# A change to a kernel

A Trainium2 kernel in raw Bass. Each change is traced through the code before it is run; then its result is given, and at the end why.

## The inputs

From the reference program:

~~~python
D_MODEL = 1024
BATCH = 1
SEQ = 1024
DEPTH = 1
PLE_DIM = 256
EPS = 1e-6
GLA_HEADS = 4
GLA_DK = 64
GLA_DV = 128
GLA_RANK = 16
GLA_TAU = 16.0
GLA_CHUNK = 64
GLA_WIDTH = GLA_HEADS * GLA_DV
NSA_HEADS = 8
NSA_KV_HEADS = 2
NSA_GROUP = NSA_HEADS // NSA_KV_HEADS
NSA_DH = 64
NSA_WIDTH = NSA_HEADS * NSA_DH
NSA_KVW = NSA_KV_HEADS * NSA_DH
CMP_LEN = 32
CMP_STRIDE = 16
CMP_HIDDEN = 2 * NSA_DH
SLC_BLOCK = 64
SLC_TOPN = 16
WINDOW = 512
Q_BLOCK = 128
N_BRANCH = 3
ROPE_THETA = 500000.0
ROPE_DIM = NSA_DH // 4
MIX_WIDTH = GLA_WIDTH + NSA_WIDTH
SPLIT_SIZES = [
    GLA_HEADS * GLA_DK,
    GLA_HEADS * GLA_DK,
    GLA_WIDTH,
    GLA_RANK,
    GLA_WIDTH,
    NSA_WIDTH,
    NSA_KVW, NSA_KVW,
    NSA_KVW, NSA_KVW,
    NSA_KVW, NSA_KVW,
    NSA_HEADS * N_BRANCH,
    NSA_WIDTH,
]
IN_WIDTH = int(sum(SPLIT_SIZES))
SPLIT_POINTS = [int(v) for v in np.cumsum(SPLIT_SIZES)[:-1]]
kernel_name = "hymba_gla_nsa_sandwich_ple"
_drawn_inputs = setup_inputs
def setup_inputs(seed: int = 0) -> dict:
    key = jax.random.key(seed)
    ks = jax.random.split(key, 24)
    f32 = jnp.float32
    def nrm(k, shape, scale):
        return jax.random.normal(k, shape, f32) * scale
    def gain(k, shape):
        return 1.0 + 0.01 * jax.random.normal(k, shape, f32)
    L = DEPTH
    return {
        "x": nrm(ks[0], (BATCH, SEQ, D_MODEL), 1.0),
        "p": nrm(ks[1], (DEPTH, BATCH, SEQ, PLE_DIM), 1.0),
        "pre_norm": gain(ks[2], (L, D_MODEL)),
        "w_in": nrm(ks[3], (L, D_MODEL, IN_WIDTH), D_MODEL ** -0.5),
        "gla_a_up": nrm(ks[4], (L, GLA_RANK, GLA_HEADS * GLA_DK), GLA_RANK ** -0.5),
        "gla_a_bias": nrm(ks[5], (L, GLA_HEADS * GLA_DK), 0.1),
        "gla_out_norm": gain(ks[6], (L, GLA_DV)),
        "cmp_pos_k": nrm(ks[7], (L, CMP_LEN, NSA_DH), 0.02),
        "cmp_w1_k": nrm(ks[8], (L, CMP_LEN * NSA_DH, CMP_HIDDEN), (CMP_LEN * NSA_DH) ** -0.5),
        "cmp_w2_k": nrm(ks[9], (L, CMP_HIDDEN, NSA_DH), CMP_HIDDEN ** -0.5),
        "cmp_pos_v": nrm(ks[10], (L, CMP_LEN, NSA_DH), 0.02),
        "cmp_w1_v": nrm(ks[11], (L, CMP_LEN * NSA_DH, CMP_HIDDEN), (CMP_LEN * NSA_DH) ** -0.5),
        "cmp_w2_v": nrm(ks[12], (L, CMP_HIDDEN, NSA_DH), CMP_HIDDEN ** -0.5),
        "w_out": nrm(ks[13], (L, MIX_WIDTH, D_MODEL), MIX_WIDTH ** -0.5),
        "post_norm": gain(ks[14], (L, D_MODEL)),
        "ple_proj": nrm(ks[15], (L, PLE_DIM, D_MODEL), PLE_DIM ** -0.5),
        "ple_gate": nrm(ks[16], (L, D_MODEL, D_MODEL), D_MODEL ** -0.5),
        "ple_norm": gain(ks[17], (L, D_MODEL)),
    }
def setup_inputs(seed=0):
    import zlib
    import numpy as np
    out = dict(_drawn_inputs(seed))
    spreads = {}
    factors = {'pre_norm': 4.432,
     'gla_out_norm': 46.924,
     'cmp_pos_k': 90.107,
     'cmp_pos_v': 157.159,
     'post_norm': 124.55,
     'ple_norm': 200.0,
     'gla_a_bias': 2.776}
    for name, (base, spread) in spreads.items():
        noise = np.random.default_rng([zlib.crc32(name.encode()), seed]).standard_normal(out[name].shape)
        drawn = base * np.exp(spread * noise) if base else spread * noise
        out[name] = __import__('jax').numpy.asarray(drawn.astype(out[name].dtype))
    for name, factor in factors.items():
        out[name] = (out[name] * factor).astype(out[name].dtype)
    return out
~~~

## The kernel

This version passes the check below. Parts that the changes do not touch are left out, as marked.

~~~python
from contextlib import ExitStack
import numpy as np
import concourse.bass as bass
from concourse import mybir
F32 = mybir.dt.float32
F32R = mybir.dt.float32r
BF16 = mybir.dt.bfloat16
U16 = mybir.dt.uint16
# ... lines 9 to 14 stand in the diff
KD = DM // P
EPS = 1e-6
GH, GDK, GDV, RANK = 4, 64, 128, 16
NH, NKV, DH = 8, 2, 64
GRP = NH // NKV
CLEN, CSTR = 32, 16
NCMP = (SEQ - CLEN) // CSTR + 1
CROWS = SEQ // CSTR + NCMP
WINDOW = 512
WT = WINDOW // P + 1
# ... lines 25 to 33 left out
M_WIN, M_CMP = SEQ, SEQ + WT * P
M_END = M_CMP + NCMP + 7 * 8 + 1
def shape_constants():
# ... lines 37 to 53 left out
    low = 0xF14A
# ... lines 55 to 72 left out
def build_program(nc, a):
    chunks = chunk_plan()
    cidx = {c[0]: i for i, c in enumerate(chunks)}
    piece0 = [sum(c[2] for c in chunks[:i]) for i in range(len(chunks) + 1)]
# ... lines 77 to 85 left out
    def sb(name, shape, dt, at):
        return nc.alloc_sbuf_tensor_at(name, shape, dt, offset=at)
# ... lines 88 to 92 left out
    R6 = region(32)
# ... lines 94 to 116 left out
    def sm(name, shape, dt=F32, size=4):
        n = size
        for s in shape[1:]:
            n *= s
        at = small[0]
        small[0] += (n + 31) // 32 * 32
        assert small[0] <= R8 + int(7.9 * 1024)
        return sb(name, shape, dt, at)
    CT = sm("consts", [P, C_END])
    gpre = sm("pre_gain", [P, KD])
    st = sm("stats", [P, 3, 8])
    st2 = sm("stats_gated", [P, 3, 8])
    GT = sm("gates", [P, NT, NH, 3])
    VC = sm("vc_hi_lo", [P, NKV, P], F32R)
    KCN = sm("kc_tok", [P, NKV, DH])
# ... lines 132 to 137 stand in the diff
    HC = sb("cmp_h", [P, 2, P], F32, R6 + 16384)
    HCT = sb("cmp_hT", [P, 2, 128], F32, R6 + 17408)
    SC = sb("cmp_sig", [P, 2, P], F32, R6 + 18432)
    GAU = sb("gla_a_up", [P, 256], F32, R4 + 20480)
    GGN = sb("gla_gain", [P, GDV], F32, R4 + 21504)
    GBI = sb("gla_bias", [P, 2], F32, R4 + 22016)
    GLS = sb("gla_softplus", [P, 2, SEQ], F32, R6)
# ... lines 145 to 159 left out
    QS = sb("qT_hi_lo", [P, NH, SEQ], F32R, R1)
    K1 = sb("kT_hi_hi", [P, 4, SEQ], F32R, R1 + 32768)
    K2 = sb("kT_lo_lo", [P, 4, SEQ], F32R, R1 + 49152)
    PSL = sb("p_slc", [P, 2, GRP, SEQ], F32, R3)
    PWN = sb("p_win", [P, 2, GRP, WT * P], F32, R4)
# ... lines 165 to 172 stand in the diff
    MGh = sb("mix_glaT_hi", [P, 4, SEQ], F32R, R1)
    MGl = sb("mix_glaT_lo", [P, 4, SEQ], F32R, R1 + 16384)
    MNh = sb("mix_nsaT_hi", [P, 4, SEQ], F32R, R6)
    MNl = sb("mix_nsaT_lo", [P, 4, SEQ], F32R, R6 + 16384)
    H = sb("h_tok", [P, NT, DM], F32, R1 + 32768)
# ... lines 178 to 190 left out
    PSUM = ctx.enter_context(nc.psum_tensor("psum", [P, 8, 512], F32))
    def bank(i):
        return PSUM[:, i, :]
    def sem(name):
        return ctx.enter_context(nc.semaphore(name))
# ... lines 196 to 231 left out
    s_mk = sem("masks_in")
# ... lines 233 to 259 left out
    s_gend = sem("gla_end")
    s_qtr = sem("qk_turned")
    s_qhi = sem("qk_hi")
    s_qlo = sem("qk_lo")
    s_qk = sem("scores")
# ... lines 265 to 270 stand in the diff
    s_pt = sem("probs_turned")
    s_phi = sem("pT_hi_made")
    s_plo = sem("pT_lo_made")
    s_pv = sem("pv_done")
    s_ob = sem("o_half_copied")
# ... lines 276 to 317 left out
    def wait_read(eng, c, b):
        eng.wait_ge(s_eva if reader(c, b) == "A" else s_evd, read_count[c, b])
    def wait_chunk_read(eng, c):
        last = {reader(c, b): b for b in range(chunks[c][3])}
        for b in last.values():
            wait_read(eng, c, b)
# ... lines 324 to 332 left out
    def wait_used(eng, i):
        c, k = piece[i]
        if k < final_piece(c):
            eng.wait_ge(s_wused, used_count[i])
        elif k == chunks[c][2] - 1:
            eng.wait_ge(s_bank, bank0[c + 1])
        else:
            eng.wait_ge(s_bank, bank0[c] + 4)
# ... lines 341 to 356 left out
    EARLY = 4
    TRING, ORING = 2, 2
    steps = [(kv, qt, br) for kv in range(NKV) for qt in qorder[kv] for br in range(3)]
    def span(qt, br):
        if br == 0:
            return 0, NCMP
        n = qt + 1 if br == 1 else min(qt + 1, WT)
        return (qt + 1 - n) * P, n * P
    units = []
    first_unit = []
    for s, (kv, qt, br) in enumerate(steps):
# ... lines 368 to 374 stand in the diff
        + [(kind, h, 1) for hs in ((0, 1), (2, 3)) for kind in "qk" for h in (hs if kind == "q" else (hs[0] // 2, hs[0] // 2 + 2))]
    first_half = 9
    stack_bank = [4, 5, 0, 2, 4, 5, 4, 5, 4] + [1, 3] * 4
    gate_bank = {"nzA": (1, 3, 0, 2), "nzB": (1, 3, 6, 7)}
    def buffer_free(s):
        if s < 6:
            return 0
        late = EARLY <= s // 3 < EARLY + 2 and s % 3 == 1
        return first_unit[s - 5 + late]
    def stacks_needed(step):
        kv, qt, br = step
        if qt >= NT // 2:
            return len(stacks)
        last = [("q", 2 * kv + 1, 0), ("c", 0, 0) if br == 0 else ("k", (br - 1) * NKV + kv, 0)]
        return max(stacks.index(x) for x in last) + 1
    def attention_timeline():
        ops, after = {}, {}
# ... lines 392 to 404 left out
        for u, (kind, _, half) in enumerate(stacks):
            before = [v for v in range(u) if stack_bank[v] == stack_bank[u]]
            ops["stack_turn", u] = "P", {"q": 450, "k": 1130, "c": 450}[kind], 0
            after["stack_turn", u] = [("stack_lo", v) for v in before[-1:]] \
                + [("gate_mm", KD - 1), ("gate_mul", u % 2)] * half
            ops["stack_hi", u] = "A", {"q": 1220, "k": 500, "c": 280}[kind], 0
            after["stack_hi", u] = [("stack_turn", u)]
            ops["stack_lo", u] = "V", {"q": 1420, "k": 600, "c": 280}[kind], 0
# ... lines 413 to 436 stand in the diff
            after["low", u] = [("high", u)]
            ops["values", u] = "P", 430, s
            after["values", u] = [("low", u), ("output", j - ORING), ("gate_mul", 3)]
        for j in range(2 * NT):
            ops["half", j] = "A", 600, 3 * j + 2
# ... lines 442 to 449 stand in the diff
        while len(line) < len(ops):
            best = None
            for rank, kind in enumerate(kinds):
                if not queue[kind]:
                    continue
                op = kind, queue[kind][0]
                deps = [d for d in after[op] if d in ops]
                if any(d not in end for d in deps):
                    continue
                eng, dur, s = ops[op]
# ... lines 460 to 464 left out
            eng, dur, _ = ops[op]
# ... lines 466 to 469 left out
    timeline = attention_timeline()
    scaled = {"V": s_normd, "A": s_norma, "P": s_norm}
    def probs(s):
        kv, qt, br = steps[s]
        if br == 2 and s // 3 < EARLY:
            return PSL[:, (s // 3) % 2, :, 512:1024]
        return (PCM, PSL, PWN)[br][:, (s // 3) % 2]
    def spread(copy, b):
        n, half = divmod(b - 2, 2)
        ps, t0 = bank(b), half * 512
        for kv in range(NKV):
# ... lines 481 to 487 left out
    def _(sp):
# ... lines 489 to 527 left out
        for i in range(piece0[1], piece0[cidx["woA"]]):
# ... lines 529 to 533 left out
            if i == piece0[cidx["nzB"]] + 4:
                sp.wait_ge(s_qtr, 4)
                sp.dma_start(MK[:], a["masks"]).then_inc(s_mk, 16)
# ... lines 537 to 557 left out
    def _(pe):
        pe.wait_ge(s_const, 32)
        for half in range(2):
# ... lines 561 to 569 left out
        def project(name, tokens, ready=None, begin=0):
            c = cidx[name]
            _, moving, kt, banks, _ = chunks[c]
            cuts = [(0, 48), (48, 176), (176, 304)] if name == "ag" else \
                [(m * P, (m + 1) * P) for m in range(4)]
            for k in range(kt):
# ... lines 576 to 578 left out
                kk, col = divmod(k, 2) if name in wide else (k, 0)
                first, final = kk == 0, k >= final_piece(c)
                xh, xl = tokens(kk)
                for b in range(4 * col, 4 * col + 4) if name in wide else range(banks):
# ... lines 583 to 588 left out
                    if moving:
                        lo, hi = cuts[b if name in gate_bank else b // 2]
                        ts = slice(0, 512) if name in gate_bank else slice(b % 2 * 512, b % 2 * 512 + 512)
                        ops = ((wh[:, lo:hi], xh[:, ts]), (wh[:, lo:hi], xl[:, ts]), (wl[:, lo:hi], xh[:, ts]))
                        out = bank(gate_bank[name][b] if name in gate_bank else b)[0:hi - lo, :]
                    else:
                        t = place(c, b)[0] if name in wide else b
                        ts = slice(t * P, t * P + P)
                        ops = ((xh[:, ts], wh), (xh[:, ts], wl), (xl[:, ts], wh))
# ... lines 598 to 724 left out
        def gate_piece(k):
# ... lines 726 to 729 left out
            for b in range(4):
                if k == 0 and b < 2:
                    wait_read(pe, cidx["nzA"], b)
                elif k == 0:
                    pe.wait_ge(s_oge, gate_bank["nzB"][b] + 1)
# ... lines 735 to 742 left out
        def stack_turn(u):
            kind, h, half = stacks[u]
            before = [v for v in range(u) if stack_bank[v] == stack_bank[u]]
            if before:
                pe.wait_ge(s_qlo, before[-1] + 1)
            elif half:
                wait_read(pe, cidx["nzB"], u - first_half)
# ... lines 750 to 753 left out
            for i in range(4):
# ... lines 755 to 758 left out
                elif kind == "k":
                    for r in (slice(0, 64), slice(64, 128)):
                        mm = pe.matmul(bank(stack_bank[u])[r, i * P:(i + 1) * P], KSW[:, t, h], ident,
                                       start=True, stop=True)
            if kind == "c":
                for kv in range(NKV):
                    for r in (slice(0, 64), slice(64, 128)):
# ... lines 766 to 790 stand in the diff
            kv, qt, br = steps[s]
            if i == 0:
                for e in sorted(set(scaler[br])):
                    pe.wait_ge(scaled[e], scaled_count(e, s))
            if u >= TRING:
                pe.wait_ge(s_plo, u - TRING + 1)
            else:
                pe.wait_ge(s_qlo, first_half)
# ... lines 799 to 802 left out
            mm.then_inc(s_pt, 1)
        def values(u):
            s, i = units[u]
            kv, qt, br = steps[s]
            first = br == 0
# ... lines 808 to 811 left out
            elif first:
                wait_read(pe, cidx["nzB"], 2 + j)
            pe.wait_ge(s_plo, u + 1)
            n = NCMP if br == 0 else P
            v = VC[0:n, kv] if br == 0 else VS[:, span(qt, br)[0] // P + i, br - 1, kv]
            pe.matmul(bank(6 + j % ORING), v, PTh[0:n, u % 4], start=first, stop=False)
            pe.matmul(bank(6 + j % ORING), v, PTl[0:n, u % 4], start=False, stop=last).then_inc(s_pv, 1)
# ... lines 819 to 824 stand in the diff
                values(n)
            elif kind == "gate_mm":
                gate_piece(n)
            elif kind == "stack_turn":
                stack_turn(n)
        pe.wait_ge(s_ttr, GRP * len(steps))
        for u in range(8):
            if u == 6:
                pe.wait_ge(s_oev, 2 * NT)
            for i in range(4):
                t = 4 * (u % 2) + i
                mm = pe.transpose(bank(u)[:, i * P:(i + 1) * P], GZ[:, t, (u // 2) * P:(u // 2 + 1) * P], ident)
            mm.then_inc(s_mtr, 1)
        def mixed(k):
# ... lines 839 to 860 left out
        def turned_h(group):
            def tokens(k):
                pe.wait_ge(s_hlo, KD * group + k + 1)
# ... lines 864 to 870 left out
        project("ppA", turned_p, lambda b: pe.wait_ge(s_hlo, KD + b + 1))
# ... lines 872 to 886 left out
    def _(act):
        chain = [0]
        def link(ins):
            chain[0] += 1
            ins.then_inc(s_a, 1)
            act.wait_ge(s_a, chain[0])
# ... lines 893 to 903 left out
        for u in range(2 * KD):
# ... lines 905 to 909 left out
            act.activation(XTh[:, k, half * 512:half * 512 + 512], bank(u % 8), ACT.Copy,
                           scale=gpre[:, k:k + 1]).then_inc(s_xhi, 1)
        def read_out(c, banks=None):
            name = chunks[c][0]
            for b in banks or range(chunks[c][3]):
                ps, done = bank(b), bank0[c] + b + 1
                mine = reader(c, b) == "A"
                out = None
                if name in plain and mine:
                    act.wait_ge(s_bank, done)
                    scale = 1.0
                    if name == "gqk":
                        out = GQK[:, b // 2, b % 2 * 512:b % 2 * 512 + 512]
                        scale = GDK ** -0.5 if b < 4 else 1.0
# ... lines 924 to 970 left out
        def decay_exponents(lev):
# ... lines 972 to 974 left out
            act.activation(halves(x, z, False), halves(x, z, False), ACT.Exp, scale=1.0 / 16).then_inc(s_dec_e, 1)
        def decays_from_start():
            act.wait_ge(s_lv, 10)
            act.activation(XB[1][:], GB[:], ACT.Exp, scale=1.0 / 16).then_inc(s_dec_t, 1)
            act.activation(GBL[:], GB[:].rearrange("p c (t j) -> p c t j", j=P)[:, :, :, P - 1], ACT.Exp,
                           scale=1.0 / 16)
        def decays_to_end():
            act.wait_ge(s_ddk, 1)
            act.activation(XB[2][:], XB[2][:], ACT.Exp, scale=1.0 / 16).then_inc(s_dec_t, 1)
# ... lines 984 to 1036 left out
        def gate_sigmoid(b):
# ... lines 1038 to 1043 left out
            act.activation(SG[:, b % 2], bank(gate_bank["nzB"][b]), ACT.Sigmoid).then_inc(s_sig, 1)
        def stack_hi(u):
            kind, h, half = stacks[u]
            act.wait_ge(s_qtr, u + 1)
            cols, ps = slice(half * 512, half * 512 + 512), bank(stack_bank[u])
# ... lines 1049 to 1051 left out
            elif kind == "k":
                ins = act.activation(K1[:, h, cols], ps, ACT.Copy)
            else:
                ins = act.activation(KC1[:, :, 0:NCMP], ps[:, 0:P].rearrange("p (c j) -> p c j", c=2)[:, :, 0:NCMP],
                                     ACT.Copy)
            ins.then_inc(s_qhi, 1)
        def exponent(n):
# ... lines 1059 to 1067 stand in the diff
            act.wait_ge(s_pt, u + 1)
            if u >= 4:
                act.wait_ge(s_pv, u - 3)
            act.activation(PTh[0:n, u % 4], bank(4 + u % TRING)[0:n], ACT.Copy).then_inc(s_phi, 1)
        def output_half(j):
# ... lines 1073 to 1076 left out
        def scale_act(n):
            s, g = divmod(n, GRP)
            nk = span(*steps[s][1:])[1]
            act.wait_ge(s_rg, s + 1)
            x = probs(s)[:, g, 0:nk]
            act.activation(x, x, ACT.Copy, scale=RG[:, n:n + 1]).then_inc(s_norma, 1)
# ... lines 1083 to 1088 stand in the diff
                tile_hi(n)
            elif kind == "half":
                output_half(n)
            elif kind == "gate_hi":
                split_hi(piece0[cidx["nzB"]] + n)
            elif kind == "gate_sig":
# ... lines 1095 to 1120 left out
        def turn_h(group):
            for k in range(KD):
                act.wait_ge(s_htr, KD * group + k + 1)
# ... lines 1124 to 1146 left out
    def _(pool):
        def inverse_rms(mean_eps, out, total, n, width, done):
            pool.tensor_scalar(mean_eps, total, 1.0 / n, EPS, ALU.mult, ALU.add).then_inc(s_mean, 1)
# ... lines 1150 to 1155 left out
        for group in range(2):
            ts = slice(4 * group, 4 * group + 4)
            pool.wait_ge(s_a, sum(t < ts.stop for t in SUM_ACT))
            pool.wait_ge(s_ssq_d, sum(t < ts.stop for t in SUM_DVE))
            inverse_rms(st[:, 1, ts], st[:, 2, ts], st[:, 0, ts], DM, 4, s_rms)
        def split_lo(i):
            c, k = piece[i]
            w = chunks[c][4]
            pool.wait_ge(s_whi, i + 1)
            pool.tensor_tensor(w_lo(i)[:, 0:w], raw[:, i % RAW, 0:w],
                               w_hi(i)[:, 0:w].bitcast(F32), ALU.subtract).then_inc(s_wlo, 1)
        def decay_keys(lev):
            z, x = LEVELS[lev], XB[lev % 3]
            pool.wait_ge(s_dec_e, lev + 1)
            pool.tensor_tensor(halves(x, z, True), halves(x, z, True), halves(GQK[:, 2:4], z, True),
                               ALU.mult).then_inc(s_dec_x, 1)
        decayed = {("gv", 4): 0, ("gv", 5): 1, ("gv", 6): 2, ("kv3", 4): 3, ("kv3", 5): 4, ("kv3", 6): 5,
                   ("nq", 3): 6}
        for i in range(piece0[cidx["nzB"]] + 2):
            split_lo(i)
            c, k = piece[i]
            if (chunks[c][0], k) in decayed:
                decay_keys(decayed[chunks[c][0], k])
            if chunks[c][0] == "nzA" and k in (5, 7):
                half = (k - 5) // 2
# ... lines 1181 to 1196 stand in the diff
                                                ("pgB", st2, s_ess, 4, s_er)):
                if i == piece0[cidx[name]] + 5:
                    pool.wait_ge(total, n)
                    ts = slice(n - 4, n)
                    inverse_rms(stats[:, 1, ts], stats[:, 2, ts], stats[:, 0, ts], DM, 4, done)
        def last_rms(t):
            ts = slice(4 + t, 5 + t)
            pool.wait_ge(s_tss, t + 1)
            inverse_rms(st2[:, 1, ts], st2[:, 2, ts], st2[:, 0, ts], DM, 1, s_tr)
        def add_last(t, half, cols):
            pool.wait_ge(s_to, t + half + 1)
            pool.wait_ge(s_oh, 16 * 4)
            pool.dma_start(a["out"][0, (4 + t) * P:(5 + t) * P, cols], normed(t)[:, cols],
                           accum_op=ALU.add).then_inc(s_acc, 16)
# ... lines 1211 to 1217 left out
        for half in range(2):
            add_last(3, half, slice(512 * half, 512 * half + 512))
    @block.vector
    def _(dve):
        chain = [0]
        def link(ins):
            chain[0] += 1
            ins.then_inc(s_d, 1)
            dve.wait_ge(s_d, chain[0])
        dve.wait_ge(s_const, 32)
        def sum_squares(n):
# ... lines 1229 to 1232 left out
            dve.tensor_tensor_reduce(GV[:, 0:2].rearrange("p a b -> p (a b)"), XN[:, t], XN[:, t], 1.0, 0.0,
                                     ALU.mult, ALU.add, st[:, 0, t:t + 1]).then_inc(s_ssq_d, 1)
        def scale_x(group):
            dve.wait_ge(s_rms, group + 1)
            for t in range(4 * group, 4 * group + 4):
                dve.wait_ge(s_x[t], 16)
                dve.tensor_scalar(XN[:, t], XN[:, t], st[:, 2, t:t + 1], None, ALU.mult).then_inc(s_xn, 1)
# ... lines 1240 to 1243 left out
        for u in range(2 * KD):
# ... lines 1245 to 1249 left out
            dve.scalar_tensor_tensor(XTl[:, k, cols], bank(u % 8), gpre[:, k:k + 1],
                                     XTh[:, k, cols].bitcast(F32), ALU.mult, ALU.subtract).then_inc(s_xlo, 1)
        def read_out(c):
            name = chunks[c][0]
            for b in range(chunks[c][3]):
                ps, done = bank(b), bank0[c] + b + 1
# ... lines 1256 to 1258 left out
                if name in plain:
                    dve.wait_ge(s_bank, done)
                    if name == "gqk":
                        out = GQK[:, b // 2, b % 2 * 512:b % 2 * 512 + 512]
                        if b < 4:
                            dve.tensor_scalar(out, ps, GDK ** -0.5, None, ALU.mult).then_inc(s_evd, 1)
# ... lines 1265 to 1272 left out
                    dve.tensor_copy(out, ps).then_inc(s_evd, 1)
                elif name == "kv3":
                    dve.wait_ge(s_vhi, b + 1)
                    v = ps.rearrange("p (r w c) -> p r w c", r=2, w=2)[:, :, 1]
                    dve.tensor_tensor(VS[:, b, :, :, DH:P], v.rearrange("p r (c d) -> p r c d", c=2),
                                      VS[:, b, :, :, 0:DH].bitcast(F32), ALU.subtract).then_inc(s_evd, 1)
# ... lines 1279 to 1281 left out
                elif name in ("gz", "nzA"):
                    dve.wait_ge(s_sig, b + 1 + (8 if name == "nzA" else 0))
                    out = GZ[:, b] if name == "gz" else NZ[:, b, 0:512]
                    dve.tensor_tensor(out, bank(gate_bank[name][b]) if name in gate_bank else ps, SG[:, b % 2],
                                      ALU.mult).then_inc(s_evd, 1)
# ... lines 1287 to 1369 left out
        for n in range(2):
            ins = dve.tensor_tensor(HC[0:CROWS, n], bank(6 + n)[0:CROWS, 0:P], SC[0:CROWS, n], ALU.mult)
# ... lines 1372 to 1386 left out
        for t in range(NT):
            ins = dve.tensor_tensor(ATT[:, t], ident.unsqueeze(1).to_broadcast([P, GH, P]),
# ... lines 1389 to 1406 left out
        dve.tensor_tensor(XB[2][:].rearrange("p c (t j) -> p (c t) j", j=P),
                          b3[:, :, P - 1:P].to_broadcast([P, 2 * NT, P]), b3, ALU.subtract).then_inc(s_ddk, 1)
# ... lines 1409 to 1412 left out
        dve.tensor_tensor(GQK[:, 0:2], GQK[:, 0:2], XB[1][:], ALU.mult).then_inc(s_qdec, 1)
        dve.wait_ge(s_dec_t, 2)
        dve.wait_ge(s_dec_x, 7)
        dve.tensor_tensor(GQK[:, 2:4], GQK[:, 2:4], XB[2][:], ALU.mult).then_inc(s_kdec, 1)
# ... lines 1417 to 1423 left out
        for t in range(NT - 1):
# ... lines 1425 to 1427 left out
            for ct in range(2):
                for par in range(2):
                    r, cols = slice(64 * par, 64 * par + 64), slice(par * P, (par + 1) * P)
                    new, add = state(t + 1)[r, ct, cols], bank(t)[r, ct * 256 + par * P:ct * 256 + (par + 1) * P]
                    if t == 0:
                        ins = dve.tensor_copy(new, add)
                    else:
                        ins = dve.scalar_tensor_tensor(new, state(t)[r, ct, cols], GBL[r, ct, t:t + 1], add,
# ... lines 1436 to 1440 left out
        for t in range(NT):
            wait_read(dve, cidx["gz"], t)
            z = GZ[:, t].rearrange("p (h d) -> p h d", h=GH)
            dve.tensor_tensor(z, z, GGN[:].unsqueeze(1).to_broadcast([P, GH, GDV]), ALU.mult).then_inc(s_gain, 1)
        def gate_gla(half):
            for t in range(4 * half, 4 * half + 4):
                dve.wait_ge(s_orms, half + 1)
                dve.wait_ge(s_gain, t + 1)
                for h in range(GH):
                    hs = slice(h * P, (h + 1) * P)
                    i = t * GH + h
                    ins = dve.scalar_tensor_tensor(GZ[:, t, hs], GV[:, t, hs], GSS[:, 2, i:i + 1], GZ[:, t, hs],
                                                   ALU.mult, ALU.mult)
                ins.then_inc(s_gend, 1)
# ... lines 1455 to 1457 left out
        def gate_mul(b):
            dve.wait_ge(s_sig, 8 + 4 + b + 1)
            dve.tensor_tensor(NZ[:, b, 512:1024], bank(gate_bank["nzB"][b]), SG[:, b % 2], ALU.mult).then_inc(s_evd, 1)
        def stack_lo(u):
            kind, h, half = stacks[u]
            dve.wait_ge(s_qhi, u + 1)
            cols, ps = slice(half * 512, half * 512 + 512), bank(stack_bank[u])
            if kind == "q":
                for par in range(2):
                    ins = dve.tensor_tensor(QS[64:128, 2 * h + par, cols], ps[64 * par:64 * par + 64],
                                            QS[0:64, 2 * h + par, cols].bitcast(F32), ALU.subtract)
            elif kind == "k":
                ins = dve.tensor_tensor(K2[:, h, cols], ps, K1[:, h, cols].bitcast(F32), ALU.subtract)
            else:
                for kc in (KC1, KC2):
                    dve.memset(kc[:, :, NCMP:NCMP + 1].bitcast(F32), 0.0)
                ins = dve.tensor_tensor(KC2[:, :, 0:NCMP],
# ... lines 1475 to 1504 stand in the diff
            dve.wait_ge(s_rg, s + 1)
            x = probs(s)[:, g, 0:nk]
            dve.tensor_scalar(x, x, RG[:, n:n + 1], None, ALU.mult).then_inc(s_normd, 1)
        def tile_lo(u):
            s, i = units[u]
            n = min(P, span(*steps[s][1:])[1])
            dve.wait_ge(s_phi, u + 1)
            dve.tensor_tensor(PTl[0:n, u % 4], bank(4 + u % TRING)[0:n], PTh[0:n, u % 4].bitcast(F32),
                              ALU.subtract).then_inc(s_plo, 1)
        def output_tile(j):
            kv, qt, _ = steps[3 * j]
# ... lines 1516 to 1518 left out
            for par in range(2):
                ins = dve.tensor_tensor(OT[64 * par:64 * par + 64], o[:, :, par], ob[:, :, par], ALU.add)
            ins.then_inc(s_oev, 1)
            dve.wait_ge(s_oev, j + 1)
            if j == 0:
                wait_read(dve, cidx["nzB"], 3)
            z = NZ[:, 2 * kv:2 * kv + 2, qt * P:(qt + 1) * P]
            dve.tensor_tensor(z, z, OT[:], ALU.mult).then_inc(s_nend, 1)
# ... lines 1527 to 1532 stand in the diff
                scale_dve(n)
            elif kind == "low":
                tile_lo(n)
            elif kind == "output":
                output_tile(n)
            elif kind == "gate_mul":
# ... lines 1539 to 1541 left out
        for u in range(8):
            cols = slice(u % 2 * 512, u % 2 * 512 + 512)
            dve.wait_ge(s_mhi, u + 1)
            dve.tensor_tensor(MGl[:, u // 2, cols], bank(u), MGh[:, u // 2, cols].bitcast(F32),
                              ALU.subtract).then_inc(s_mlo, 1)
        for m in range(4):
            dve.wait_ge(s_nhi, m + 1)
            dve.tensor_tensor(MNl[:, m], NZ[:, m], MNh[:, m].bitcast(F32), ALU.subtract).then_inc(s_nlo, 1)
        def add_normed(x, t, stats, gain, done):
            link(dve.scalar_tensor_tensor(TMP[:, t % 3], x[:, t], stats[:, 2, t:t + 1], gain[:],
                                          ALU.mult, ALU.mult))
            dve.tensor_tensor(H[:, t], H[:, t], TMP[:, t % 3], ALU.add).then_inc(done, 1)
# ... lines 1554 to 1557 left out
        def turn_h(group):
            for k in range(KD):
                cols = slice(group * 512, group * 512 + 512)
                dve.wait_ge(s_hhi, KD * group + k + 1)
                dve.tensor_tensor(HTl[:, k, cols], bank(k), HTh[:, k, cols].bitcast(F32),
                                  ALU.subtract).then_inc(s_hlo, 1)
        read_out(cidx["woA"])
        for u in range(4):
            cols = slice(u % 2 * 512, u % 2 * 512 + 512)
            dve.wait_ge(s_pphi, u + 1)
            dve.tensor_tensor(pTl[:, u // 2, cols], bank(4 + u), pTh[:, u // 2, cols].bitcast(F32),
                              ALU.subtract).then_inc(s_pplo, 1)
# ... lines 1570 to 1580 left out
        def last_e(t, half):
# ... lines 1582 to 1584 left out
            dve.tensor_tensor(g, bank(4 * half + t), g, ALU.mult).then_inc(s_te, 1)
        def last_out(t):
            dve.wait_ge(s_tr, t + 1)
            for half in range(2 if t == 3 else 1):
                cols = slice(512 * half, 512 * half + 512) if t == 3 else slice(0, DM)
                dve.scalar_tensor_tensor(normed(t)[:, cols], GATE[:, 4 + t, cols], st2[:, 2, 4 + t:5 + t],
                                         GPL[:, cols], ALU.mult, ALU.mult).then_inc(s_to, 1)
# ... lines 1592 to 1618 left out
~~~

## The check

Each version is built for the chip and then run in the instruction-level simulator with its race detector on. The run must end, and the outputs must be finite and agree with the reference within bounds. A version can fail by a data race, a semaphore race, a deadlock, NaN or inf, wrong values, a read of memory that it has not written, or a refusal by the build. The simulator fills memory that was never written with NaN and refuses most reads of bytes that still belong to an earlier tile.

## Change 1, to the kernel above

~~~diff
--- before.py
+++ after.py
@@ -9,6 +9,7 @@
 U32 = mybir.dt.uint32
 ALU = mybir.AluOpType
 ACT = mybir.ActivationFunctionType
+FREE = mybir.AxisListType.X
 P = 128
 SEQ, DM = 1024, 1024
 NT = SEQ // P
@@ -132,6 +133,7 @@
     NM = sm("neg_max", [P, 4 * 48])
     SU = sm("exp_sum", [P, 4 * 48])
     RG = sm("gate_over_sum", [P, 4 * 48])
+    CMX = sm("cmp_max", [P, 2, GRP])
     ident = CT[:, C_ID:C_ID + P]
     W2 = sm("cmp_w2", [P, 2, DH])
     PB = sm("cmp_pos", [P, 2, 16])
@@ -165,8 +167,8 @@
     PCM = sb("p_cmp", [P, 2, GRP, 64], F32, R4 + 20480)
     PTh = sb("pT_hi", [P, 4, 512], F32R, R2)
     PTl = sb("pT_lo", [P, 4, 512], F32R, R2 + 8192)
-    KC1 = sb("kcT_hi_hi", [P, NKV, 64], F32R, R6 + 7168)
-    KC2 = sb("kcT_lo_lo", [P, NKV, 64], F32R, R6 + 7680)
+    KC = sb("kcT_hi_lo", [P, NKV, 2, 64], F32R, R6 + 7168)
+    KC1, KC2 = KC[:, :, 0], KC[:, :, 1]
     MK = sb("masks", [P, M_END], U16, R6)
     OB = sb("o_low_half", [64, 512], F32, R6 + 4096)
     OT = sb("o_sum", [P, 2, P], F32, R6 + 6144)
@@ -265,6 +267,14 @@
     s_ttr = sem("scores_masked")
     s_exp = sem("probs")
     s_rg = sem("gate_over_sum")
+    s_rcp = sem("sum_inverted")
+    s_cqk = sem("cmp_scores")
+    s_csum = sem("cmp_scores_summed")
+    s_cmask = sem("cmp_scores_masked")
+    s_cmax = sem("cmp_max_made")
+    s_csub = sem("cmp_max_taken")
+    s_cexp = sem("cmp_probs")
+    s_cadd = sem("cmp_probs_summed")
     s_norm = sem("probs_scaled")
     s_normd = sem("probs_scaled_dve")
     s_norma = sem("probs_scaled_act")
@@ -368,7 +378,25 @@
         first_unit.append(len(units))
         units += [(s, i) for i in range(-(-span(qt, br)[1] // P))]
     first_unit.append(len(units))
-    scaler = ("PPPP", "VPAP", "VPAP")
+    scaler = ("P", "APAP", "VPAP")
+    events, event_of = [], {}
+    for s_, (kv_, qt_, br_) in enumerate(steps):
+        for g_ in range(GRP if br_ else 1):
+            event_of[s_, g_] = len(events)
+            events.append((s_, g_))
+    def masked_count(s, g):
+        return sum(1 for t, h in events[:event_of[s, g] + 1] if steps[t][2])
+    def compressed_count(s):
+        return s // 3 + 1
+    def bank_pair(s, g):
+        return event_of[s, g] % 2 * 2
+    def pair_freed(s, g):
+        return events[event_of[s, g] - 2] if event_of[s, g] >= 2 else None
+    def scores_at(s, g):
+        nk = span(*steps[s][1:])[1]
+        first = 128 if nk == 640 else 0
+        b = bank_pair(s, g)
+        return PSUM[:, b:b + 2].rearrange("p a b -> p (a b)")[:, first:first + nk], 512 - first
     def scaled_count(e, s):
         return sum(scaler[br].count(e) for _, _, br in steps[:s + 1])
     stacks = [("q", h, 0) for h in range(4)] + [("c", 0, 0)] + [("k", h, 0) for h in (0, 2, 1, 3)] \
@@ -413,24 +441,39 @@
             after["stack_lo", u] = [("stack_hi", u)]
         for s, step in enumerate(steps):
             nk = span(*step[1:])[1]
+            freed = pair_freed(s, 0)
+            after_pair = lambda f: [] if f is None else [("mask_max", GRP * f[0] + f[1]) if steps[f[0]][2] else ("csum", f[0])]
+            reuse = ("turn", buffer_free(s) - 1)
+            if step[2] == 0:
+                ops["cscore", s] = "P", 500, s
+                after["cscore", s] = after_pair(freed) + [("stack_lo", stacks_needed(step) - 1)]
+                for kind, eng, dur, *deps in (("csum", "V", 650, ("cscore", s), reuse), ("cmask", "G", 950, ("csum", s)),
+                                              ("cmax", "V", 400, ("cmask", s)), ("csub", "G", 950, ("cmax", s)),
+                                              ("cexp", "A", 550, ("csub", s)), ("gate", "V", 600, ("cexp", s)),
+                                              ("gates", "G", 400, ("gate", s)), ("cscale", "G", 950, ("gates", s))):
+                    ops[kind, s] = eng, dur, s
+                    after[kind, s] = deps
+                continue
             for g in range(GRP):
                 n = GRP * s + g
-                ops["score", n] = "P", 0.83 * nk + 60, s
-                after["score", n] = [("mask_max", n - 2), ("stack_lo", stacks_needed(step) - 1)]
+                ops["score", n] = "P", 0.9 * nk + 60, s
+                after["score", n] = after_pair(pair_freed(s, g)) + [("stack_lo", stacks_needed(step) - 1)]
                 ops["mask_max", n] = "V", 1.04 * nk + 120, s
-                after["mask_max", n] = [("score", n), ("turn", buffer_free(s) - 1)]
+                after["mask_max", n] = [("score", n), reuse]
                 ops["exponent", n] = "A", 0.83 * nk + 250, s
                 after["exponent", n] = [("mask_max", n)]
                 e = scaler[step[2]][g]
-                ops["scale" + e, n] = e if e != "P" else "G", {"V": 0.6, "A": 0.83, "P": 3.6}[e] * nk + 150, s
-                after["scale" + e, n] = [("gate", s)]
-            ops["gate", s] = "V", 250, s
+                ops["scale" + e, n] = e if e != "P" else "G", {"V": 0.6, "A": 0.83, "P": 3.0}[e] * nk + 150, s
+                after["scale" + e, n] = [("gates", s)]
+            ops["gate", s] = "V", 180, s
             after["gate", s] = [("exponent", GRP * s + GRP - 1)]
+            ops["gates", s] = "G", 400, s
+            after["gates", s] = [("gate", s)]
         for u, (s, i) in enumerate(units):
             j = s // 3
             ops["turn", u] = "P", 430, s
-            after["turn", u] = [("scale" + scaler[steps[s][2]][g], GRP * s + g) for g in range(GRP)] \
-                + [("low", u - TRING), ("gate_mm", KD - 1), ("stack_lo", first_half - 1)]
+            after["turn", u] = ([("scale" + scaler[steps[s][2]][g], GRP * s + g) for g in range(GRP)]
+                                if steps[s][2] else [("cscale", s)]) + [("low", u - TRING), ("gate_mm", KD - 1), ("stack_lo", first_half - 1)]
             ops["high", u] = "A", 600, s
             after["high", u] = [("turn", u), ("values", u - 4)]
             ops["low", u] = "V", 720, s
@@ -442,8 +485,8 @@
             after["half", j] = [("values", first_unit[3 * j + 3] - 1), ("output", j - 1)]
             ops["output", j] = "V", 900, 3 * j + 2
             after["output", j] = [("half", j)]
-        kinds = ["values", "half", "output", "low", "high", "turn", "gate", "scaleV", "scaleA", "scaleP",
-                 "exponent", "mask_max", "score", "gate_mul", "gate_sig", "stack_lo", "stack_hi", "stack_turn",
+        kinds = ["values", "half", "output", "low", "high", "turn", "gate", "gates", "cmax", "cexp", "csub", "cmask", "cscale", "scaleV", "scaleA", "scaleP",
+                 "exponent", "csum", "mask_max", "cscore", "score", "gate_mul", "gate_sig", "stack_lo", "stack_hi", "stack_turn",
                  "gate_lo", "gate_hi", "gate_mm"]
         queue = {k: sorted(n for kind, n in ops if kind == k) for k in kinds}
         free, end, line = {"P": 0, "V": 7000, "A": 3000, "G": 0}, {}, []
@@ -766,25 +809,35 @@
                         mm = pe.matmul(bank(stack_bank[u])[r, kv * 64:kv * 64 + NCMP], KCN[0:NCMP, kv],
                                        ident[0:NCMP, 0:NCMP], start=True, stop=True)
             mm.then_inc(s_qtr, 1)
+        def wait_pair(s, g):
+            freed = pair_freed(s, g)
+            if freed and steps[freed[0]][2]:
+                pe.wait_ge(s_ttr, masked_count(*freed))
+            elif freed:
+                pe.wait_ge(s_csum, compressed_count(freed[0]))
+        def compressed_scores(s):
+            kv, qt, _ = steps[s]
+            wait_pair(s, 0)
+            pe.wait_ge(s_qlo, stacks_needed(steps[s]))
+            for g in range(GRP):
+                mm = pe.matmul(bank(bank_pair(s, 0))[:, g * P:(g + 1) * P], QS[:, kv * GRP + g, qt * P:(qt + 1) * P],
+                               KC[:, kv].rearrange("p a j -> p (a j)"), start=True, stop=True)
+            mm.then_inc(s_cqk, 1)
         def scores(n):
             s, g = divmod(n, GRP)
             kv, qt, br = steps[s]
             k0, nk = span(qt, br)
-            if n >= 2:
-                pe.wait_ge(s_ttr, n - 1)
+            wait_pair(s, g)
             if g == 0:
                 pe.wait_ge(s_qlo, stacks_needed(steps[s]))
             lhs = QS[:, kv * GRP + g, qt * P:(qt + 1) * P]
-            for c0 in range(0, nk, 512):
-                w = min(512, nk - c0) if br else NCMP + 1
-                out = bank(n % 2 * 2 + c0 // 512)[:, 0:w]
-                if br == 0:
-                    kk = [KC1[:, kv], KC2[:, kv]]
-                else:
-                    ks = slice(k0 + c0, k0 + c0 + w)
-                    kk = [K1[:, (br - 1) * NKV + kv, ks], K2[:, (br - 1) * NKV + kv, ks]]
-                pe.matmul(out, lhs, kk[0], start=True, stop=False)
-                mm = pe.matmul(out, lhs, kk[1], start=False, stop=True)
+            out, cut = scores_at(s, g)
+            for c0, c1 in ((0, min(cut, nk)), (cut, nk)):
+                if c0 < c1:
+                    ks = slice(k0 + c0, k0 + c1)
+                    h = (br - 1) * NKV + kv
+                    pe.matmul(out[:, c0:c1], lhs, K1[:, h, ks], start=True, stop=False)
+                    mm = pe.matmul(out[:, c0:c1], lhs, K2[:, h, ks], start=False, stop=True)
             mm.then_inc(s_qk, 1)
         def turn(u):
             s, i = units[u]
@@ -819,6 +872,8 @@
         for kind, n in timeline:
             if kind == "score":
                 scores(n)
+            elif kind == "cscore":
+                compressed_scores(n)
             elif kind == "turn":
                 turn(n)
             elif kind == "values":
@@ -1059,9 +1114,13 @@
             s, g = divmod(n, GRP)
             kv, qt, br = steps[s]
             nk = span(qt, br)[1]
-            act.wait_ge(s_ttr, n + 1)
+            act.wait_ge(s_ttr, masked_count(s, g))
             act.activation(probs(s)[:, g, 0:nk], probs(s)[:, g, 0:nk], ACT.Exp, bias=NM[:, n:n + 1],
                            scale=-1.0, accum_out=SU[:, n:n + 1]).then_inc(s_exp, 1)
+        def compressed_exponent(s):
+            act.wait_ge(s_csub, compressed_count(s))
+            x = probs(s)[:, :, 0:NCMP]
+            act.activation(x, x, ACT.Exp, scale=DH ** -0.5).then_inc(s_cexp, 1)
         def tile_hi(u):
             s, i = units[u]
             n = min(P, span(*steps[s][1:])[1])
@@ -1083,6 +1142,8 @@
         for kind, n in timeline:
             if kind == "exponent":
                 exponent(n)
+            elif kind == "cexp":
+                compressed_exponent(n)
             elif kind == "scaleA":
                 scale_act(n)
             elif kind == "high":
@@ -1181,16 +1242,46 @@
                 pool.wait_ge(s_og, 4 * half + 4)
                 ts = slice(4 * GH * half, 4 * GH * half + 4 * GH)
                 inverse_rms(GSS[:, 1, ts], GSS[:, 2, ts], GSS[:, 0, ts], GDV, 4 * GH, s_orms)
-        for kind, n in timeline:
-            if kind == "gate_lo":
-                split_lo(piece0[cidx["nzB"]] + n)
-            if kind != "scaleP":
-                continue
+        def compressed_mask(s):
+            qt = steps[s][1]
+            x, m0 = probs(s)[:, :, 0:NCMP], M_CMP + 7 * 8 - 8 * qt
+            pool.wait_ge(s_csum, compressed_count(s))
+            pool.tensor_tensor(x, x, MK[:, m0:m0 + NCMP].bitcast(BF16).unsqueeze(1).to_broadcast([P, GRP, NCMP]),
+                               ALU.add).then_inc(s_cmask, 1)
+        def compressed_less_max(s):
+            x = probs(s)[:, :, 0:NCMP]
+            pool.wait_ge(s_cmax, compressed_count(s))
+            pool.tensor_tensor(x, x, CMX[:, (s // 3) % 2].unsqueeze(2).to_broadcast([P, GRP, NCMP]),
+                               ALU.subtract).then_inc(s_csub, 1)
+        def gates(s):
+            kv, qt, br = steps[s]
+            n = slice(GRP * s, GRP * s + GRP)
+            pool.wait_ge(s_rcp, s + 1)
+            pool.tensor_tensor(RG[:, n], RG[:, n], GT[:, qt, kv * GRP:(kv + 1) * GRP, br], ALU.mult).then_inc(s_rg, 1)
+        def compressed_scale(s):
+            x = probs(s)[:, :, 0:NCMP]
+            pool.wait_ge(s_rg, s + 1)
+            pool.tensor_tensor(x, x, RG[:, GRP * s:GRP * s + GRP].unsqueeze(2).to_broadcast([P, GRP, NCMP]),
+                               ALU.mult).then_inc(s_norm, 1)
+        def scale_pool(n):
             s, g = divmod(n, GRP)
             nk = span(*steps[s][1:])[1]
             pool.wait_ge(s_rg, s + 1)
             pool.tensor_scalar(probs(s)[:, g, 0:nk], probs(s)[:, g, 0:nk], RG[:, n:n + 1], None,
                                ALU.mult).then_inc(s_norm, 1)
+        for kind, n in timeline:
+            if kind == "gate_lo":
+                split_lo(piece0[cidx["nzB"]] + n)
+            elif kind == "cmask":
+                compressed_mask(n)
+            elif kind == "csub":
+                compressed_less_max(n)
+            elif kind == "gates":
+                gates(n)
+            elif kind == "cscale":
+                compressed_scale(n)
+            elif kind == "scaleP":
+                scale_pool(n)
         for i in range(piece0[cidx["woA"]], len(piece)):
             split_lo(i)
             for name, stats, total, n, done in (("woB", st, s_hss, 4, s_hr), ("pgA", st, s_hss, 8, s_hr),
@@ -1475,30 +1566,45 @@
                                         ps[:, 0:P].rearrange("p (c j) -> p c j", c=2)[:, :, 0:NCMP],
                                         KC1[:, :, 0:NCMP].bitcast(F32), ALU.subtract)
             ins.then_inc(s_qlo, 1)
+        def ready_buffer(s):
+            if s < 2:
+                dve.wait_ge(s_mk, 16)
+                dve.wait_ge(s_gend, NT)
+            if s == 3 * EARLY:
+                wait_read(dve, cidx["nzB"], 3)
+            if s >= 6:
+                dve.wait_ge(s_pt, buffer_free(s))
+        def compressed_sum(s):
+            ready_buffer(s)
+            dve.wait_ge(s_cqk, compressed_count(s))
+            v = bank(bank_pair(s, 0)).rearrange("p (g a j) -> p g j a", g=GRP, a=2)
+            dve.tensor_reduce(probs(s)[:, :, 0:NCMP], v[:, :, 0:NCMP], FREE, ALU.add).then_inc(s_csum, 1)
+        def compressed_max(s):
+            if s >= 6:
+                dve.wait_ge(s_csub, compressed_count(s) - 2)
+            dve.wait_ge(s_cmask, compressed_count(s))
+            dve.tensor_reduce(CMX[:, (s // 3) % 2], probs(s)[:, :, 0:NCMP], FREE, ALU.max).then_inc(s_cmax, 1)
         def mask_max(n):
             s, g = divmod(n, GRP)
             kv, qt, br = steps[s]
             nk = span(qt, br)[1]
-            m0 = {0: M_CMP + 7 * 8 - 8 * qt, 1: SEQ - nk, 2: M_WIN + WT * P - nk}[br]
-            dve.wait_ge(s_qk, n + 1)
-            if n == 0:
-                dve.wait_ge(s_mk, 16)
-                dve.wait_ge(s_gend, NT)
-            if g == 0 and s == 3 * EARLY:
-                wait_read(dve, cidx["nzB"], 3)
-            if g == 0 and s >= 6:
-                dve.wait_ge(s_pt, buffer_free(s))
-            ps = PSUM[:, n % 2 * 2:n % 2 * 2 + 2].rearrange("p a b -> p (a b)")[:, 0:nk]
-            dve.tensor_tensor_reduce(probs(s)[:, g, 0:nk], ps, MK[:, m0:m0 + nk].bitcast(BF16),
+            m0 = {1: SEQ - nk, 2: M_WIN + WT * P - nk}[br]
+            if g == 0:
+                ready_buffer(s)
+            dve.wait_ge(s_qk, masked_count(s, g))
+            dve.tensor_tensor_reduce(probs(s)[:, g, 0:nk], scores_at(s, g)[0], MK[:, m0:m0 + nk].bitcast(BF16),
                                      -(DH ** -0.5), 3.0e38, ALU.add, ALU.min,
                                      NM[:, n:n + 1]).then_inc(s_ttr, 1)
         def gate_over_sum(s):
             kv, qt, br = steps[s]
             n = slice(GRP * s, GRP * s + GRP)
-            dve.wait_ge(s_exp, GRP * (s + 1))
-            link(dve.reciprocal(RG[:, n], SU[:, n]))
-            dve.tensor_tensor(RG[:, n], RG[:, n], GT[:, qt, kv * GRP:(kv + 1) * GRP, br],
-                              ALU.mult).then_inc(s_rg, 1)
+            if br == 0:
+                dve.wait_ge(s_cexp, compressed_count(s))
+                dve.tensor_reduce(SU[:, n], probs(s)[:, :, 0:NCMP], FREE, ALU.add).then_inc(s_cadd, 1)
+                dve.wait_ge(s_cadd, compressed_count(s))
+            else:
+                dve.wait_ge(s_exp, masked_count(s, GRP - 1))
+            dve.reciprocal(RG[:, n], SU[:, n]).then_inc(s_rcp, 1)
         def scale_dve(n):
             s, g = divmod(n, GRP)
             nk = span(*steps[s][1:])[1]
@@ -1527,6 +1633,10 @@
         for kind, n in timeline:
             if kind == "mask_max":
                 mask_max(n)
+            elif kind == "csum":
+                compressed_sum(n)
+            elif kind == "cmax":
+                compressed_max(n)
             elif kind == "gate":
                 gate_over_sum(n)
             elif kind == "scaleV":
~~~

### Trace

1. The hunks, in order.
 - `FREE` is a new name for axis X. `CMX` [128, 2, 4] F32 is 32 bytes per partition in the small region.
 - `KC1` and `KC2` become halves of one tile `KC` at R6+7168.
 - Eight new semaphores appear: `s_rcp`, `s_cqk`, `s_csum`, `s_cmask`, `s_cmax`, `s_csub`, `s_cexp`, `s_cadd`.
 - `scaler` becomes ("P", "APAP", "VPAP"). `events`, `masked_count`, `bank_pair`, `pair_freed` and `scores_at` are new.
 - The timeline model gives each compressed step (br 0) its own chain cscore, csum, cmask, cmax, csub, cexp, gate, gates, cscale, with `continue` before the per-head loop.
 - PE: `compressed_scores` is added, and `scores` handles br 1 and 2 only. ACT: `compressed_exponent`, and `exponent` waits on `masked_count`.
 - Pool: mask, subtract, gates and scale. DVE: `ready_buffer`, two reductions, a changed `mask_max` and `gate_over_sum`.

2. `KC` is [128, 2, 2, 64] F32R, which is 2*2*64*4 = 1024 bytes, so R6+7168 to R6+8192. The old pair took 512 bytes each at 7168 and 7680, the same span. `stack_lo` memsets column `NCMP:NCMP + 1` of both halves, with NCMP = (1024-32)/16+1 = 63, so all 64 columns of each half are written. `KC[:, kv].rearrange("p a j -> p (a j)")` is 128 contiguous columns. This closes clean.

3. Are four matmuls with `start=True` in one bank harmful? Group g writes columns 128g to 128g+127 of `bank(bank_pair(s, 0))`, 512 fp32 in all. The Trainium skill's PSUM page says that a starting matmul clears the written bits over the bank and not the data, and no later matmul accumulates here. Each product holds hi columns in 0..63 and lo columns in 64..127. `compressed_sum` views them as "p g j a" and adds over a for j below 63. VectorE may read PSUM, and the output goes to SBUF. The values match the old two-matmul sum.

4. Bank reuse. Event 0 is (0,0) on pair 0, event 1 is (1,0) on pair 2, event 2 is (1,1) on pair 0 with freed (0,0). `wait_pair(1, 1)` therefore waits `s_csum` >= 1. Event 3 is (1,2), freed (1,0), waiting `s_ttr` >= `masked_count(1, 0)` = 1. Event 9 is (3,0) on pair 2: freed is event 7, (2,2), whose masked count is 7. The first user of each pair is covered by `pe.wait_ge(s_qlo, stacks_needed(steps[s]))`. The reads precede the rewrites.

5. Widths. Only nk = 640 gets `first = 128`: columns 128 to 767, cut at 512-128 = 384, pieces of 384 and 256, each inside one bank. For nk = 1024 the cut is 512. For nk = 128 the second range has c0 = 512 and c1 = 128 and is skipped. This also closes.

6. Compressed chain, step 0: PE raises `s_cqk` to 1, DVE sums and raises `s_csum` to 1, Pool adds the mask after waiting on that, DVE takes the maximum after `s_cmask`, Pool subtracts after `s_cmax`, ACT takes exp after `s_csub`. DVE reduces to `SU`, waits `s_cadd` >= 1, then writes `RG` and raises `s_rcp`. Pool multiplies by the gate after `s_rcp` >= s+1, then scales after `s_rg`. No Pool operand is in PSUM. `MK` on Pool is behind `s_csum`, itself behind `dve.wait_ge(s_mk, 16)` in `ready_buffer`. `CMX` has two slots; step 6 waits `s_csub` >= 1, the reader of step 0. Sign: `scale=DH ** -0.5` on x minus max gives the same softmax as the negated form.

7. Order of increments on `s_norm`. `cscale` and `scaleP` both raise it, yet they are separate queues in `kinds`, with `cscale` ranked ahead. `turn` waits `scaled_count("P", s)`: 1 for step 0, 3 for step 1, 5 for step 2. Could `cscale` of step 3 come before the two `scaleP` of step 2? Its input `gates` 3 may follow `gates` 2 closely, since step 3's exponentials need nothing from step 2's gate. If it did, the turn of step 2 could pass too early. The selection lines of the scheduler are left out, so this stays possible only.

8. Who counts on `s_ttr`? Formerly `mask_max` ran for every n from 0 to 4*48-1, because steps has 2*8*3 = 48 entries and GRP is 4: 192 increments. Now the timeline gives `mask_max` only to br 1 and br 2, because br 0 leaves by `continue`. The increment is `NM[:, n:n + 1]).then_inc(s_ttr, 1)`, and `compressed_sum` raises `s_csum` instead. The new total is 32 steps * 4 = 128.

9. Every wait on that semaphore must now fit 128. `exponent` uses `masked_count(s, g)`, at most 128. `wait_pair` uses `masked_count(*freed)`, at most 128. After the PE timeline stands an unchanged line: `pe.wait_ge(s_ttr, GRP * len(steps))`. It still asks for 4*48 = 192. It lies between two hunks and neither touches it.

10. Can anything else raise `s_ttr`? The added code does not. An unseen extra increment among the masks' own in the old code would have broken the old exact waits such as `act.wait_ge(s_ttr, n + 1)`, which depended on one increment per mask. So the value stops at 128, and PE waits for 64 increments that no instruction supplies.

11. What hangs behind it: the following `pe.transpose` loop that raises `s_mtr` never starts, so the mixing, the output projection and everything after it never run. The wait is independent of timing or the chosen order.

12. Remaining places. `s_exp` waits in `gate_over_sum` use `masked_count(s, GRP - 1)`, and ACT increments it once per masked head, so they agree. `s_rg` rises once per step, and its waits ask s+1 with `gates` in sorted order. `s_qk` rises once per masked head, matching `mask_max`. The small region grows by 32 bytes; its total cannot be formed from the printed lines.

13. Weighing. The arithmetic of the new compressed path holds. The `s_norm` order in step 7 is a possible race that depends on unseen lines. The stale wait for 192 against a maximum of 128 is certain on every schedule. The forecast is that the run stops on the tensor queue after the attention timeline and never ends.

Verdict before the run: it deadlocks (chance of passing: 2 in 100).

### Result

The version deadlocked.

~~~text
DeadlockException: Deadlock detected!
simulate(): machine quiescent with 68 timeline(s) still parked — deadlock:
  core 0 I-340: parked on SemWait { wait: SyncWait { sync_type: semaphore, id: 120, ant_name: Some("w_lo_made"), wait_mode: sem_ge_imm, wait_value: Some(65), wait_reg: None }, receive_overhead_ns: 0 }
  core 0 I-4531: parked on SemWait { wait: SyncWait { sync_type: semaphore, id: 178, ant_name: Some("scores_masked"), wait_mode: sem_ge_imm, wait_value: Some(192), wait_reg: None }, receive_overhead_ns: 29 }
~~~

## Trying a fix

Step 9 of the trace found this: `scores_masked` is `s_ttr`, and 192 is the tensor queue's `GRP * len(steps)` against 128 masked heads. The message shows two of 68 parked timelines; its `w_lo_made` wait for 65 is likely a consequence. The repair counts masked heads only.

~~~diff
--- before.py
+++ after.py
@@ -883,5 +883,5 @@
             elif kind == "stack_turn":
                 stack_turn(n)
-        pe.wait_ge(s_ttr, GRP * len(steps))
+        pe.wait_ge(s_ttr, masked_count(len(steps) - 1, GRP - 1))
         for u in range(8):
             if u == 6:
~~~

`masked_count(47, 3)` is 128, which `mask_max` supplies. The last compressed sum is already covered by `wait_pair(46, 1)`, so banks 0 to 3 are free for the transposes. The remaining risks are another old count in a left-out line and the order of `cscale` and `scaleP` on `s_norm`. The tensor queue reached the end of the timeline without a reported race, which makes the second less likely. Chance of passing: 80 in 100.

The patched version passed the check.

The run confirms that a wait for 128 on `s_ttr` can be met and that no second fault hid behind it in the simulator; the patched version was not run on a chip. The patch cures the fault: PE still waits for every masked score before the closing transposes, and nothing of the change is given up. That the `w_lo_made` wait was a consequence was said as likely, and the pass bears it out.

## Why change 1 failed

The rule is that a wait must not exceed the increments that exist, and it follows from what waiting for at least a count means. Before the change every step ran `mask_max` for each head, so the product of `GRP` and the number of steps was the exact total. A chip would hang too (not run): the Trainium skill's page on debugging hangs lists unsatisfiable semaphore waits as a cause.

The trace in hindsight. The forecast was right, and steps 8 and 9 decided it. Step 10 rested partly on left-out lines, arguing from the old exact waits that nothing unseen raises `s_ttr`; the two runs fit that, since the count fell short of the old total and reached the new one. Step 7 left open whether `cscale` of step 3 could reach `s_norm` before the two `scaleP` of step 2; the selection lines are left out. The patched version has the same code there and passed, so the simulator found no fault in that order; nothing is settled about a chip. Step 11 said that the `pe.transpose` loop never starts, which fits I-4531.

To carry over. When a change takes some increments off a semaphore, recount every wait on that semaphore against the increments left, including a closing total such as `GRP * len(steps)` that no hunk touches.
